# A change to a kernel

A Trainium2 kernel in raw Bass. Each change is traced through the code before it is run; then its result is given, and at the end why.

## The inputs

From the reference program:

~~~python
D_MODEL = 1024
BATCH = 1
SEQ = 1024
DEPTH = 1
DEC_BATCH = 8
DEC_SEQ = 8
PAST_LEN = 8192
PAGE_SIZE = 128
N_META = 16
CHUNK = 64
CONV_W = 4
GDN_HEADS = 4
GDN_DK = 128
GDN_DV = 128
SSD_HEADS = 8
SSD_P = 64
SSD_N = 128
SSD_GROUPS = 2
GDN_QK = GDN_HEADS * GDN_DK
GDN_V = GDN_HEADS * GDN_DV
SSD_INNER = SSD_HEADS * SSD_P
SSD_BC = SSD_GROUPS * SSD_N
MIX_WIDTH = GDN_V + SSD_INNER
GDN_CONV_DIM = 2 * GDN_QK + GDN_V
SSD_CONV_DIM = SSD_INNER + 2 * SSD_BC
IN_DIM = GDN_CONV_DIM + GDN_V + 2 * GDN_HEADS + SSD_INNER + SSD_CONV_DIM + SSD_HEADS
N_EGROUPS = 4
E_PER_GROUP = 8
N_EXPERTS = N_EGROUPS * E_PER_GROUP
TOP_K = 2
D_EXPERT = D_MODEL // 2
MOE_BLOCK = 128
DEEPNORM_ALPHA = (2 * DEPTH) ** 0.25
DEEPNORM_BETA = (8 * DEPTH) ** -0.25
EPS = 1e-6
kernel_name = 'hymba_gdn_ssd_hmoe_step'
~~~

The reference program's inputs, by name, type and shape:

~~~text
x_prompt: float32 [1, 1024, 1024]
x_sample: float32 [8, 8, 1024]
state_gdn: float32 [1, 8, 4, 128, 128]
state_gdn_conv: float32 [1, 8, 3, 1536]
state_ssd: float32 [1, 8, 8, 64, 128]
state_ssd_conv: float32 [1, 8, 3, 1024]
meta_tokens: float32 [16, 1024]
w_in: float32 [1, 1024, 3600]
gdn_conv_w: float32 [1, 4, 1536]
gdn_a_log: float32 [1, 4]
gdn_dt_bias: float32 [1, 4]
gdn_norm_w: float32 [1, 128]
ssd_conv_w: float32 [1, 4, 1024]
ssd_conv_b: float32 [1, 1024]
ssd_a_log: float32 [1, 8]
ssd_dt_bias: float32 [1, 8]
ssd_d: float32 [1, 8]
ssd_norm_w: float32 [1, 512]
w_out: float32 [1, 1024, 1024]
ln1_g: float32 [1, 1024]
ln1_b: float32 [1, 1024]
router_g: float32 [1, 1024, 4]
router_e: float32 [1, 1024, 32]
w1: float32 [1, 32, 1024, 512]
w3: float32 [1, 32, 1024, 512]
w2: float32 [1, 32, 512, 1024]
ln2_g: float32 [1, 1024]
ln2_b: float32 [1, 1024]
~~~

## The kernel

This version passes the check below. Parts that the changes do not touch are left out, as marked.

~~~python
from contextlib import ExitStack
import numpy as np
import concourse.bass as bass
from concourse import mybir
F32 = mybir.dt.float32
I32 = mybir.dt.int32
ALU = mybir.AluOpType
ACT = mybir.ActivationFunctionType
AX = mybir.AxisListType.X
P = 128
D = 1024
KT = D // P
META, SEQ = 16, 1024
SB, SL = 8, 8
TP = META + SEQ
TS = SB * SL
T = TP + TS
C = 104
NT = TP // C
NTT = NT + 1
GH, DK = 4, 128
SH, SP_, SN, SG = 8, 64, 128, 2
NH = GH + SH
CT = 20
CW = 4
E, EG, EPG = 32, 4, 8
DE = 512
BLK = 128
NBMAX = (2 * T) // BLK + E
ALPHA = 2.0 ** 0.25
EPS = 1e-6
NS = 3
TN = T // NS
LEVELS = 7
SLEVELS = 3
BETA, EGAM, EREV, NBEG, DT, DTE = 0, 4, 16, 28, 32, 40
NCF = 48
START = dict.fromkeys((
# ... lines 39 to 45 stand in the diff
    out = [same & (k <= m), same & (k > m)]
    for level in range(LEVELS):
        b = 2 ** level
        out.append(same & (k // (2 * b) == m // (2 * b)) & (k // b % 2 == 0) & (m // b % 2 == 1))
    return np.stack(out, 1).astype(np.float32)
def constants():
    c = {}
    c["c_masks"] = masks(C, C)
    c["c_smasks"] = masks(TS, SL)
    c["c_ident"] = np.eye(P, dtype=np.float32)
    seq = np.arange(TS) // SL
    c["c_seqrow"] = np.broadcast_to((seq[None, None, :] == np.arange(SB)[None, :, None]), (P, SB, TS)).astype(np.float32)
    c["c_seqcol"] = (seq[:, None] == np.arange(SB)[None, :]).astype(np.float32)
    valid = np.ones((C, NTT), np.float32)
# ... lines 60 to 65 stand in the diff
    c["c_before"] = (k < m).astype(np.float32)
    return c
def program(nc, a):
    ctx = ExitStack()
    with ctx:
        sem_names = {}
        starts = {}
        def sem(*names):
            for n in names:
                sem_names[n] = nc.alloc_semaphore(name=n)
                starts[n] = START.get(n.rstrip("01"), START.get(n, 0))
# ... lines 77 to 85 left out
        S = sem_names
        def sb(name, shape, dt=F32):
            return ctx.enter_context(nc.sbuf_tensor("sb_" + name, shape, dt))
# ... lines 89 to 91 left out
        ones = sb("ones", [P, P])
        mhalf = sb("mhalf", [P, 32])
# ... lines 94 to 100 left out
        lnrow = sb("lnrow", [P, 2, D])
# ... lines 102 to 117 left out
        bank = [ctx.enter_context(nc.psum_tensor(f"bank{i}", [P, 512], F32)) for i in range(8)]
        PE, DVE = nc.tensor, nc.vector
        def bc(ap, *shape):
            return ap.unsqueeze(len(shape) - 1).broadcast_to(list(shape))
        def bc1(ap, *shape):
            return ap.unsqueeze(1).broadcast_to(list(shape))
        A = Arena()
# ... lines 125 to 141 left out
        sem("p_const", "p_x", "p_tap", "p_ones", "h_mm", "h_cp", "h_v", "h_a", "h_gam")
        for r in range(NW):
            sem(*[f"{n}{r}" for n in ("p_w", "p_mm", "p_raw", "p_conv", "p_exp", "p_one", "p_rec", "p_silu", "p_store", "p_state", "p_past")])
# ... lines 145 to 149 left out
        with nc.Block() as block:
            @block.sync
            def _(sp_):
# ... lines 153 to 163 left out
                sp_.dma_start(lnrow[:], a["ln_rows"][:, 0:2, :]).then_inc(S["p_const"], 16)
                def load(j, r):
                    sp_.wait_ge(S[f"p_mm{r}"], j + 1)
                    sp_.dma_start(wring[r], a["w_conv"][bass.ds(NW * j + r, 1)].rearrange("c p k m -> (c p) k m")).then_inc(S[f"p_w{r}"], 16)
                def store(j, r):
                    n = NW * j + r
                    sp_.wait_ge(S[f"p_raw{r}"], j + 2)
                    sp_.dma_start(a["o_pconv"][:, bass.ds(n, 1), :].rearrange("p c s -> p (c s)"), raw[r][:, TP:PADT]).then_inc(S[f"p_state{r}"], 16)
                    sp_.dma_start(a["o_sconv"][:, bass.ds(n, 1), :, :].rearrange("p c b s -> p (c b) s"), sample_part(raw[r], SL, CW - 1)).then_inc(S[f"p_state{r}"], 16)
# ... lines 173 to 189 left out
            def _(act):
                for k in range(KT):
                    act.dma_start(xT[:, k, :], a["xT"][:, k, :]).then_inc(S["p_x"], 16)
                act.wait_ge(S["h_mm"], 1)
                act.activation(sm[:], bank[7][0:C, 0:NTT * 16].rearrange("p (t c) -> p t c", c=16), ACT.Copy).then_inc(S["h_cp"], 1)
                act.wait_ge(S["h_v"], 2)
                act.activation(sp[1], sp[1], ACT.Exp, scale=-1.0).then_inc(S["h_a"], 1)
                act.activation(coef[:, :, BETA:BETA + GH], sm[:, :, 0:GH], ACT.Exp, scale=-1.0).then_inc(S["h_a"], 1)
                act.activation(sp[3], halog.unsqueeze(1).broadcast_to([P, NTT, NH])[0:C], ACT.Exp).then_inc(S["h_a"], 1)
                act.wait_ge(S["h_v"], 3)
                act.activation(sp[2], sp[4], ACT.Ln).then_inc(S["h_a"], 1)
                act.wait_ge(S["h_gam"], 1)
                act.activation(coef[:, 0:NT, EGAM:EGAM + NH], bank[0][0:C, 0:NT * NH].rearrange("p (t c) -> p t c", c=NH), ACT.Exp).then_inc(S["h_a"], 1)
                act.activation(coef[:, 0:NT, EREV:EREV + NH], bank[1][0:C, 0:NT * NH].rearrange("p (t c) -> p t c", c=NH), ACT.Exp).then_inc(S["h_a"], 1)
                act.activation(gend[:], bank[2][:, 0:NT * NH].rearrange("p (t c) -> p t c", c=NH), ACT.Exp).then_inc(S["h_a"], 1)
                act.activation(coef[0:TS, NT, EGAM:EGAM + NH], bank[3][0:TS, 0:NH], ACT.Exp).then_inc(S["h_a"], 1)
                act.activation(coef[0:TS, NT, EREV:EREV + NH], bank[4][0:TS, 0:NH], ACT.Exp).then_inc(S["h_a"], 1)
                act.activation(sgend[:], bank[5][:, 0:SB * NH].rearrange("p (t c) -> p t c", c=NH), ACT.Exp).then_inc(S["h_a"], 1)
                with act.Fori(0, CT // NW) as j:
                    for r in range(NW):
                        act.wait_ge(S[f"p_mm{r}"], j + 2)
                        act.wait_ge(S[f"p_past{r}"], j + 1)
                        b0 = 3 * r
                        done = CW - 1
                        act.activation(raw[r][:, done:done + TN], bank[b0][:, 0:TN], ACT.Copy)
                        act.activation(raw[r][:, done + TN:done + 2 * TN], bank[b0 + 1][:, 0:TN], ACT.Copy)
                        act.activation(raw[r][:, done + 2 * TN:PADT], bank[b0 + 2][:, 0:TP - 2 * TN], ACT.Copy)
                        act.activation(sample_part(raw[r], CW - 1, SL), bank[b0 + 2][:, TP - 2 * TN:TN].rearrange("p (b s) -> p b s", b=SB), ACT.Copy).then_inc(S[f"p_raw{r}"], 1)
                        act.wait_ge(S[f"p_conv{r}"], j + 1)
                        act.activation(eneg[r], acc[r], ACT.Exp, scale=-1.0).then_inc(S[f"p_exp{r}"], 1)
            @block.tensor
            def _(pe):
                pe.wait_ge(S["p_const"], 16 * 12)
                pe.wait_ge(S["p_x"], 16 * KT)
                pe.wait_ge(S["p_ones"], 2)
                for t in range(NTT):
                    n = C if t < NT else TS
                    for k in range(KT):
                        last = pe.matmul(bank[7][0:n, 16 * t:16 * t + 16], xT[:, k, C * t:C * t + n], wsm[:, k, :],
                                         start=(k == 0), stop=(k == KT - 1))
                last.then_inc(S["h_mm"], 1)
                pe.wait_ge(S["h_v"], 6)
                g10 = gdec[:, 0:NT, :].rearrange("p t c -> p (t c)")
                pe.matmul(bank[0][0:C, 0:NT * NH], mask[:, INC, :], g10, start=True, stop=True)
                pe.matmul(bank[1][0:C, 0:NT * NH], mask[:, GT, :], g10, start=True, stop=True)
                pe.matmul(bank[2][:, 0:NT * NH], ones[0:C, :], g10, start=True, stop=True)
                pe.matmul(bank[3][0:TS, 0:NH], smask[:, INC, :], gdec[0:TS, NT, :], start=True, stop=True)
                pe.matmul(bank[4][0:TS, 0:NH], smask[:, GT, :], gdec[0:TS, NT, :], start=True, stop=True)
                pe.matmul(bank[5][:, 0:SB * NH], ones[0:TS, :], sgm.rearrange("p b c -> p (b c)"), start=True, stop=True).then_inc(S["h_gam"], 1)
                pe.wait_ge(S["h_a"], 10)
                with pe.Fori(0, CT // NW) as j:
                    for r in range(NW):
                        pe.wait_ge(S[f"p_w{r}"], 16 * j + 16)
                        pe.wait_ge(S[f"p_raw{r}"], j + 1)
                        for s in range(NS):
                            for k in range(KT):
                                last = pe.matmul(bank[3 * r + s][:, 0:TN], wring[r][:, k, :], xT[:, k, TN * s:TN * s + TN],
                                                 start=(k == 0), stop=(k == KT - 1))
                        last.then_inc(S[f"p_mm{r}"], 1)
# ... lines 249 to 317 left out
        A = Arena()
# ... lines 319 to 348 left out
        at = A(C, GH, C)
        bt = [A(C, GH, C) for _ in range(2)]
        qkm = A(C, GH, C)
        cbd = A(C, SH, C)
        th = A(C, 2, 512)
# ... lines 354 to 368 left out
        rstd = A(C, 4)
        x1 = A(C, D)
        x1T = mixT
        zero = A(P, P)
# ... lines 373 to 380 left out
        sem("z_st", "m_const", "m_zero", "l_cv", "l_xt", "l_xr", "x1_st", "lv_bt", "lv_y", "lv_ysb", "lv_z", "lv_x", "s_misc")
# ... lines 382 to 577 left out
        def tile_vector(e, i, n1, sample):
# ... lines 579 to 607 left out
            e.tensor_tensor(kh, k2, bc(rp[0:n, 0:4], n, GH, DK), ALU.mult).then_inc(S["khat"], 1)
            e.wait_ge(S["khat"], n1)
            e.tensor_tensor(kb[0:n], kh, bc(cf[0:n, BETA:BETA + GH], n, GH, DK), ALU.mult).then_inc(S["kb"], 1)
# ... lines 611 to 615 left out
            last.then_inc(S["cbd"], 1)
            e.wait_ge(S["kkqk_ps"], n1 + 1)
            e.tensor_tensor(at[0:n, :, 0:n], bank[4][0:n, 0:GH * n].rearrange("p (h n) -> p h n", n=n), dm[0:n, 0:GH, 0:n], ALU.mult).then_inc(S["at"], 1)
            e.tensor_tensor(qkm[0:n, :, 0:n], bank[5][0:n, 0:GH * n].rearrange("p (h n) -> p h n", n=n), dm[0:n, 0:GH, 0:n], ALU.mult).then_inc(S["qkm"], 1)
            e.wait_ge(S["at"], n1 + 1)
            e.tensor_tensor(bt[0][0:n, :, 0:n], at[0:n, :, 0:n], bc1(mk[0:n, LV, 0:n], n, GH, n), ALU.mult).then_inc(S["a0"], 1)
# ... lines 622 to 649 left out
            e.tensor_tensor(o3, bank[6][0:n, :].rearrange("p (h d) -> p h d", h=GH), bc(cf[0:n, EGAM:EGAM + GH], n, GH, DK), ALU.mult).then_inc(S["o1"], 1)
# ... lines 651 to 660 left out
            e.tensor_tensor(y3, bank[2][0:n, :].rearrange("p (h d) -> p h d", h=SH), bc(cf[0:n, EGAM + GH:EGAM + NH], n, SH, SP_), ALU.mult).then_inc(S["y1"], 1)
# ... lines 662 to 687 left out
            e.tensor_scalar(os_[0:n, 4:6], os_[0:n, 4:6], 1.0 / (4 * 256), EPS, ALU.mult, ALU.add).then_inc(S["osm"], 1)
# ... lines 689 to 692 left out
            e.tensor_tensor(o3, o3, bc(op_[0:n, 0:4], n, GH, DK), ALU.mult).then_inc(S["on"], 1)
            yg = y[0:n].rearrange("p (g d) -> p g d", g=SG)
            e.tensor_tensor(yg, yg, bc(op_[0:n, 4:6], n, SG, 256), ALU.mult).then_inc(S["s_misc"], 1)
# ... lines 696 to 710 left out
            e.bn_aggr(mv[0:n], st6[0:n].rearrange("p a b -> p (a b)")).then_inc(S["mv"], 1)
            e.wait_ge(S["mv"], n1)
            e.tensor_scalar(rstd[0:n, 0:1], mv[0:n, 1:2], EPS, None, ALU.add).then_inc(S["mve"], 1)
            e.wait_ge(S["rstd"], n1)
            e.scalar_tensor_tensor(rstd[0:n, 2:3], mv[0:n, 0:1], -1.0, rstd[0:n, 1:2], ALU.mult, ALU.mult).then_inc(S["nmr"], 1)
            e.wait_ge(S["xg"], n1 + 1)
            e.wait_ge(S["x1_st"], 16 * i + 16)
            e.tensor_tensor(x1[0:n], x1[0:n], lnrow[0:n, 1, :], ALU.add).then_inc(S["x1"], 1)
            e.wait_ge(S["lg_ps"], n1)
            if sample:
                e.tensor_scalar(rlog[0:n, NT, :], bank[3][0:n, 0:EG + E], 1.0, None, ALU.mult).then_inc(S["rlog"], 1)
            else:
                e.tensor_scalar(rlog[:, bass.ds(i, 1), :].rearrange("p t c -> p (t c)"), bank[3][0:n, 0:EG + E], 1.0, None, ALU.mult).then_inc(S["rlog"], 1)
        def tile_gpsimd(e, i, n1, sample):
# ... lines 725 to 727 left out
            e.wait_ge(S["d_ps"], i + 1)
            e.tensor_tensor(gm[0:n, :, 0:n], bc1(mk[0:n, INC, 0:n], n, NH, n), bc(cg[0:n], n, NH, n), ALU.mult).then_inc(S["gm"], 1)
            e.wait_ge(S["rse"], n1)
            e.tensor_tensor(rp[0:n], rs[0:n], mhalf[0:n, 0:8], ALU.pow).then_inc(S["rp"], 1)
# ... lines 732 to 735 left out
            e.tensor_tensor(xdt[0:n], x3, bc(cf[0:n, DT:DT + SH], n, SH, SP_), ALU.mult).then_inc(S["xdt"], 1)
            e.tensor_tensor(xdte[0:n], x3, bc(cf[0:n, DTE:DTE + SH], n, SH, SP_), ALU.mult).then_inc(S["xdte"], 1)
            e.wait_ge(S["dexp"], n1)
            e.tensor_tensor(dm[0:n, :, 0:n], dm[0:n, :, 0:n], bc1(mk[0:n, INC, 0:n], n, NH, n), ALU.mult).then_inc(S["dm"], 1)
            e.wait_ge(S["khat"], n1)
            e.tensor_tensor(kgn[0:n], khat[0:n], bc(cf[0:n, NBEG:NBEG + GH], n, GH, DK), ALU.mult).then_inc(S["kgn"], 1)
            e.tensor_tensor(kd[0:n], khat[0:n], bc(cf[0:n, EREV:EREV + GH], n, GH, DK), ALU.mult).then_inc(S["kd"], 1)
            e.wait_ge(S["at"], n1 + 1)
            for l in range(1, nl + 1):
# ... lines 745 to 750 left out
                e.tensor_tensor(bt[l % 2][0:n, :, 0:n], at[0:n, :, 0:n], bc1(mk[0:n, LV + l, 0:n], n, GH, n), ALU.mult).then_inc(S["lv_bt"], 1)
            if not sample:
                e.wait_ge(S["qs_ps"], n1 + 1)
                e.wait_ge(S["u_ps"], n1)
                e.tensor_tensor(St, St, bc(ge[:, 0:GH], P, GH, DK), ALU.mult).then_inc(S["sdec"], 1)
            e.wait_ge(S["xdte"], n1 + 1)
            e.tensor_tensor(x3, x3, bc(srow[0:n], n, SH, SP_), ALU.mult).then_inc(S["y3"], 1)
            e.wait_ge(S["sz"], n1)
            e.tensor_tensor(sz[0:n, 0, :], sz[0:n, 0, :], hrow[0:n, 0, :], ALU.mult).then_inc(S["sza"], 1)
            if not sample:
                e.wait_ge(S["ys_ps"], n1 + 1)
                e.tensor_tensor(Ht.rearrange("p (h d) -> p h d", h=SH), Ht.rearrange("p (h d) -> p h d", h=SH), bc(ge[:, GH:NH], P, SH, SP_), ALU.mult).then_inc(S["hdec"], 1)
# ... lines 763 to 765 left out
            e.tensor_tensor(op_[0:n, 0:6], os_[0:n, 0:6], mhalf[0:n, 0:6], ALU.pow).then_inc(S["opw"], 1)
            e.wait_ge(S["s_misc"], 4 * n1)
            e.tensor_tensor(mixed[0:n, 1, :], y[0:n], hrow[0:n, 1, :], ALU.mult).then_inc(S["mixb"], 1)
            e.wait_ge(S["mve"], n1)
            e.tensor_tensor(rstd[0:n, 1:2], rstd[0:n, 0:1], mhalf[0:n, 0:1], ALU.pow).then_inc(S["rstd"], 1)
            e.wait_ge(S["xn"], n1)
            e.wait_ge(S["x1_st"], 16 * i + 16)
            e.wait_ge(S["x1t_ps"], i + 1)
            e.tensor_tensor(x1[0:n], res[0:n], lnrow[0:n, 0, :], ALU.mult).then_inc(S["xg"], 1)
        sem("ss_in", "sh_in", "ss_wm", "ss_qm", "ss_cm", "ss_um", "ss_ps", "ss_dec", "ss_new", "sh_xm", "sh_ps", "sh_dec", "sh_new", "p_out")
        Ss = A(P, SB, GH, DK)
        um = [t[0:TS, 0:SB * DK].rearrange("p (b d) -> p b d", b=SB) for t in (gm.rearrange("p h n -> p (h n)"), x1)]
        xm = cv.rearrange("p c n -> p (c n)")[0:TS, 0:SB * 256].rearrange("p (b d) -> p b d", b=SB)
        cmk = A(P, SG, SB, TS)
# ... lines 780 to 846 left out
                    last = e.tensor_tensor(d, d, bank[4 if s == 0 else 7][:].rearrange("p (b d) -> p b d", b=2), ALU.add)
                last.then_inc(S["sh_new"], 1)
        def sample_gpsimd(e, n1, n):
# ... lines 850 to 856 stand in the diff
                if h == 0:
                    e.wait_ge(S["qs_ps"], n1 + 1)
                    e.wait_ge(S["u_ps"], n1)
                    for b in range(SB):
                        last = e.tensor_tensor(Ss[:, b], Ss[:, b], bc(sgend[:, b, 0:GH], P, GH, DK), ALU.mult)
                    last.then_inc(S["ss_dec"], 1)
            for g in range(SG):
                if g:
                    e.wait_ge(S["sh_ps"], 2)
                e.tensor_tensor(xm, bc1(xdte[0:n, 4 * g:4 * g + 4, :].rearrange("p h d -> p (h d)"), n, SB, 256), bc(seqcol[:], n, SB, 256), ALU.mult).then_inc(S["sh_xm"], 1)
# ... lines 867 to 873 left out
        with nc.Block() as block:
            @block.sync
            def _(e):
                for k in range(KT):
# ... lines 878 to 880 left out
                e.dma_start(srow, a["ssd_d"]).then_inc(S["m_const"], 16)
                for k in range(KT):
# ... lines 883 to 891 stand in the diff
                    e.dma_start(cv, a["d_conv"][bass.ds(i, 1)].rearrange("t p c n -> (t p) c n")).then_inc(S["l_cv"], 16)
                    e.wait_ge(S["z_ps"], i + 1)
                    e.dma_start(xTs, a["xT"][:, :, bass.ds(i * C, C)]).then_inc(S["l_xt"], 16)
                    e.wait_ge(S["xg"], i + 1)
# ... lines 896 to 901 stand in the diff
                e.dma_start(cv[:, :, 0:TS], a["d_sconv"]).then_inc(S["l_cv"], 16)
                e.wait_ge(S["z_ps"], NT + 1)
                e.dma_start(xTs[:, :, 0:TS], a["xT"][:, :, TP:T]).then_inc(S["l_xt"], 16)
                e.wait_ge(S["xg"], NT + 1)
                e.dma_start(res[0:TS], a["xr"][TP:T, :]).then_inc(S["l_xr"], 16)
# ... lines 907 to 909 left out
                e.dma_start(a["o_pssd"], Ht).then_inc(S["p_out"], 16)
                e.wait_ge(S["z_ps"], NT + 2)
# ... lines 912 to 924 stand in the diff
                e.wait_ge(S["m_zero"], 1)
                with e.Fori(0, NT) as i:
                    n1 = e.snap(i + 1)
                    tile_tensor(e, i, n1, False)
                tile_tensor(e, NT, NT + 1, True)
            @block.scalar
            def _(e):
                with e.Fori(0, NT) as i:
                    n1 = e.snap(i + 1)
                    tile_scalar(e, i, n1, False)
                tile_scalar(e, NT, NT + 1, True)
            @block.vector
            def _(e):
                e.memset(zero, 0.0)
                e.memset(St, 0.0)
                e.memset(Ht, 0.0).then_inc(S["m_zero"], 1)
                e.wait_ge(S["m_const"], 16 * (2 * KT + 3))
                e.wait_ge(S["m_zero"], 1)
                with e.Fori(0, NT) as i:
                    n1 = e.snap(i + 1)
                    tile_vector(e, i, n1, False)
                e.wait_ge(S["gm"], NT + 1)
                e.wait_ge(S["l_cv"], 16 * NTT)
                for g in range(SG):
                    last = e.tensor_tensor(cmk[:, g], bc1(cv[:, 18 + g, 0:TS], P, SB, TS), seqrow[:], ALU.mult)
                last.then_inc(S["ss_cm"], 1)
                tile_vector(e, NT, NT + 1, True)
            @block.gpsimd
            def _(e):
                e.wait_ge(S["m_const"], 16 * (2 * KT + 3))
                with e.Fori(0, NT) as i:
                    n1 = e.snap(i + 1)
                    tile_gpsimd(e, i, n1, False)
                tile_gpsimd(e, NT, NT + 1, True)
# ... lines 959 to 965 stand in the diff
        s3 = [A(C, NTT, EPG) for _ in range(6)]
        g4 = [A(C, NTT, EG) for _ in range(4)]
        col = [A(C, NTT) for _ in range(10)]
        el = A(C, NTT, E)
        oh32 = [A(C, NTT, E) for _ in range(3)]
        tot = [A(P, NTT, E) for _ in range(3)]
        row = [A(P, E) for _ in range(5)]
        cmp_ = A(1, NBMAX, E)
        bexp = A(1, NBMAX)
# ... lines 975 to 977 left out
        rowi = sb("rowi", [P, E], I32)
        pint = sb("pint", [C, 2 * NTT], I32)
# ... lines 980 to 985 stand in the diff
            return t.rearrange("p t (g e) -> p t g e", g=EG)
        begin()
        with nc.Block() as block:
# ... lines 989 to 995 stand in the diff
                e.wait_ge(S["r_sub"], 1)
                e.activation(g4[1], g4[1], ACT.Exp).then_inc(S["r_exp"], 1)
                e.wait_ge(S["r_sub"], 2)
# ... lines 999 to 1012 stand in the diff
                done = [0]
                def step(ins):
                    done[0] += 1
                    ins.then_inc(S["r_v"], 1)
                    e.wait_ge(S["r_v"], done[0])
                def first_max(out, x, n, width, m, work):
                    step(e.tensor_reduce(m, x, AX, ALU.max))
                    step(e.tensor_tensor(work, x, bc(m, C, NTT, width), ALU.is_equal))
                    step(e.tensor_tensor(work, work, bc1(desc[:, 0:width], C, NTT, width), ALU.mult))
# ... lines 1022 to 1028 stand in the diff
                e.tensor_tensor(g4[0], g4[0], bc(valid, C, NTT, EG), ALU.mult).then_inc(S["r_sub"], 1)
                e.wait_ge(S["r_exp"], 1)
                e.wait_ge(S["r_sub"], 1)
                step(e.tensor_reduce(col[2], g4[1], AX, ALU.add))
                step(e.reciprocal(col[2], col[2]))
                step(e.tensor_tensor(t4(el), t4(le), bc(g4[0], C, NTT, EG, EPG), ALU.mult))
# ... lines 1035 to 1051 left out
                src, dst, s_ = 0, 1, 1
                while s_ < NTT:
                    e.tensor_copy(tot[dst][:, 0:s_, :], tot[src][:, 0:s_, :])
                    step(e.tensor_tensor(tot[dst][:, s_:, :], tot[src][:, s_:, :], tot[src][:, 0:NTT - s_, :], ALU.add))
                    src, dst, s_ = dst, src, 2 * s_
# ... lines 1057 to 1070 left out
                pff, bff = pf.rearrange("p j t -> p (j t)"), bf.rearrange("p j t -> p (j t)")
                step(e.tensor_copy(desti[:], flat))
                step(e.tensor_scalar(pint[:], desti[:], BLK - 1, None, ALU.bitwise_and))
                step(e.tensor_copy(pff, pint[:]))
# ... lines 1075 to 1090 stand in the diff
        w3 = A(P, KT, DE)
        w2 = A(P, DE // P, D)
        xg = A(P, D)
        xgT = A(P, KT, P)
        th = A(P, DE)
        hm = A(P, DE)
# ... lines 1097 to 1103 stand in the diff
                return e.value_load(table[0:1, 0:1], min_val=E - 1, max_val=NBMAX - 1)
            @block.sync
            def _(e):
                last = last_block(e)
                def expert(b):
                    return e.value_load(table[0:1, bass.ds(b + 1, 1)], min_val=0, max_val=E - 1)
                def load(dst, src, ex, name):
                    half = dst.shape[1] // 2
                    rows = src.shape[1] // 2
                    for s in range(2):
                        e.dma_start(dst[:, s * half:(s + 1) * half, :],
                                    src[bass.ds(ex, 1), s * rows:(s + 1) * rows, :].rearrange("x (k p) n -> p (x k) n", p=P)).then_inc(S[name], 16)
# ... lines 1116 to 1118 left out
                e.wait_ge(S["e_h1"], 1)
                load(w1, a["w1"], ex1, "w1_in")
                e.wait_ge(S["e_h3"], 2)
                load(w3, a["w3"], ex1, "w3_in")
                load(w2, a["w2"], ex0, "w2_in")
                with e.Fori(1, last) as b:
# ... lines 1125 to 1127 left out
                    e.wait_ge(S["e_h1"], b1)
                    load(w1, a["w1"], ex, "w1_in")
                    e.wait_ge(S["e_h3"], b1 + 1)
                    load(w3, a["w3"], ex, "w3_in")
                    e.wait_ge(S["e_out"], b + 1)
                    load(w2, a["w2"], now, "w2_in")
                ex = expert(last)
                e.wait_ge(S["e_out"], last + 1)
                load(w2, a["w2"], ex, "w2_in")
# ... lines 1137 to 1146 stand in the diff
                def x_transpose(b):
                    e.wait_ge(S["e_x"], 16 * (b + 1))
                    e.wait_ge(S["e_xT"], b + 1)
                    for k in range(KT):
                        mm = e.transpose(bank[2 + k // 4][:, (k % 4) * P:(k % 4 + 1) * P], xg[:, k * P:(k + 1) * P], ident[:])
                    mm.then_inc(S["e_xT_ps"], 1)
# ... lines 1153 to 1157 left out
                def h_transpose(b):
                    e.wait_ge(S["e_hm"], b + 2)
                    e.wait_ge(S["e_hT"], b + 1)
                    for k in range(DE // P):
                        mm = e.transpose(bank[4][:, k * P:(k + 1) * P], hm[:, k * P:(k + 1) * P], ident[:])
                    mm.then_inc(S["e_hT_ps"], 1)
                def down(b):
                    e.wait_ge(S["w2_in"], 32 * (b + 1))
                    e.wait_ge(S["e_hT"], b + 2)
                    e.wait_ge(S["e_eo"], b + 1)
# ... lines 1168 to 1170 left out
                    mm.then_inc(S["e_out"], 1)
                x_transpose(0)
                e.wait_ge(S["e_xT"], 2)
# ... lines 1174 to 1176 left out
                with e.Fori(1, last + 1) as b:
                    b1 = e.snap(b + 1)
                    e.wait_ge(S["e_xT"], b1 + 1)
                    e.wait_ge(S["e_hm"], b + 1)
# ... lines 1181 to 1187 left out
                e.wait_ge(S["e_st"], 16 * (last + 1) + 16)
            @block.scalar
            def _(e):
                last = last_block(e)
                def x_copy(b):
                    e.wait_ge(S["e_xT_ps"], b + 2)
                    e.wait_ge(S["e_h3"], b + 1)
                    for s in range(2):
                        copy = e.activation(xgT[:, 4 * s:4 * s + 4, :].rearrange("p k n -> p (k n)"), bank[2 + s][:], ACT.Copy)
                    copy.then_inc(S["e_xT"], 1)
                def tanh(b):
                    e.wait_ge(S["e_h1"], b + 1)
                    e.wait_ge(S["e_s"], b + 1)
                    e.activation(th, bank[0][:], ACT.Tanh, scale=0.5).then_inc(S["e_th"], 1)
                def h_copy(b):
                    e.wait_ge(S["e_hT_ps"], b + 2)
                    e.wait_ge(S["e_out"], b + 1)
# ... lines 1205 to 1216 stand in the diff
                with e.Fori(1, last + 1) as b:
                    b1 = e.snap(b + 1)
                    bm = e.snap(b - 1)
# ... lines 1220 to 1226 left out
            def _(e):
                last = last_block(e)
                def take(b):
                    e.wait_ge(S["e_x"], 16 * b)
                    e.wait_ge(S["e_xT_ps"], b + 1)
                    e.tensor_scalar(idx[:], slot[:, bass.ds(b, 1)], 1.0, None, ALU.mult).then_inc(S["e_idx"], 1)
                def gate(b):
                    e.wait_ge(S["e_th"], b + 1)
                    e.wait_ge(S["e_hT_ps"], b + 1)
                    e.scalar_tensor_tensor(hm, th, 1.0, bank[0][:], ALU.add, ALU.mult).then_inc(S["e_s"], 1)
# ... lines 1237 to 1366 stand in the diff
    w = f["w_in"][0]
    qkv, z_a, b_a, a_a, z_b, xbc, dt_b = np.split(w, np.cumsum([1536, 512, GH, GH, 512, 1024]), axis=1)
    def kp(m):
# ... lines 1370 to 1397 left out
def kernel(**inputs):
# ... lines 1399 to 1402 left out
    aps = {n: nc.dram_tensor(n, v.shape, mybir.dt.from_np(v.dtype), kind="ExternalInput").ap() for n, v in arrays.items()}
    aps.update({n: nc.dram_tensor(n, s, F32, kind="ExternalOutput").ap() for n, s in OUTPUTS.items()})
    aps.update({n: nc.dram_tensor(n, s, F32, kind="Internal").ap() for n, s in SCRATCH.items()})
# ... lines 1406 to 1416 left out
~~~

## The check

Each version is built for the chip and then run in the instruction-level simulator with its race detector on. The run must end, and the outputs must be finite and agree with the reference within bounds. A version can fail by a data race, a semaphore race, a deadlock, NaN or inf, wrong values, a read of memory that it has not written, or a refusal by the build. The simulator fills memory that was never written with NaN and refuses most reads of bytes that still belong to an earlier tile.

## Change 1, to the kernel above

~~~diff
--- before.py
+++ after.py
@@ -39,7 +39,7 @@
     "at", "c_g", "c_sum", "cbd", "d_ps", "e_eo", "e_h3", "e_hT", "e_hT_ps", "e_hm", "e_out", "e_s", "e_xT",
     "e_xT_ps", "gm", "h_ps", "hdec", "hnew", "kd", "kgn", "kkqk_ps", "mixb", "mt_ps", "o2", "p_mm", "p_raw",
     "qkm", "qs_ps", "rlog", "snew", "x1t_ps", "xdte", "xg", "y1", "y4", "ys_ps", "z_ps"), 1)
-START.update({"c_out": 16, "e_st": 16, "p_state": 32, "p_store": 32, "x1_st": 16})
+START.update({"e_st": 16, "p_state": 32, "p_store": 32, "x1_st": 32})
 def masks(n, block):
     k, m = np.arange(n)[:, None], np.arange(n)[None, :]
     same = k // block == m // block
@@ -60,6 +60,7 @@
     valid[TS:, NT] = 0
     c["c_valid"] = valid
     c["c_tok"] = ((np.arange(C)[:, None] + C * np.arange(NTT)[None, :]) * valid).astype(np.float32)
+    c["c_spare"] = (T + np.arange(P, dtype=np.float32)[:, None] * np.ones((1, 1), np.float32))
     c["c_iota"] = np.broadcast_to(np.arange(P, dtype=np.float32), (P, P)).copy()
     c["c_desc"] = np.broadcast_to(EPG - np.arange(EPG, dtype=np.float32), (C, EPG)).copy()
     k, m = np.arange(C)[:, None], np.arange(C)[None, :]
@@ -850,7 +851,7 @@
             for h in range(GH):
                 e.wait_ge(S["u"], n1)
                 if h == 1:
-                    e.wait_ge(S["x1_st"], 16 * NT + 16)
+                    e.wait_ge(S["x1_st"], 32 * NT + 32)
                 if h >= 2:
                     e.wait_ge(S["ss_ps"], h - 1)
                 e.tensor_tensor(um[h % 2], bc1(u[0:n, h, :], n, SB, DK), bc(seqcol[:], n, SB, DK), ALU.mult).then_inc(S["ss_um"], 1)
@@ -883,9 +884,10 @@
                     e.dma_start(wo[:, k, :], a["w_out"][:, k, :]).then_inc(S["m_const"], 16)
                 e.dma_start(Ss[:], a["state_gdn"]).then_inc(S["ss_in"], 16)
                 e.wait_ge(S["m_zero"], 1)
+                for name in ("d_x1", "d_acc"):
+                    e.dma_start(a[name][T:T + P, :].rearrange("p (s c) -> p s c", c=P),
+                                zero.unsqueeze(1).broadcast_to([P, KT, P])).then_inc(S["z_st"], 16)
                 with e.Fori(0, NT) as i:
-                    e.dma_start(a["d_eo"][bass.ds((E + 2 * i) * BLK, 2 * BLK), :].rearrange("(p r) (s c) -> p (r s) c", r=2, c=P),
-                                zero.unsqueeze(1).broadcast_to([P, 2 * KT, P])).then_inc(S["z_st"], 16)
                     e.wait_ge(S["qs_ps"], i + 1)
                     e.wait_ge(S["ys_ps"], i + 1)
                     e.wait_ge(S["kkqk_ps"], i + 1)
@@ -896,6 +898,7 @@
                     e.dma_start(res, a["xr"][bass.ds(i * C, C), :]).then_inc(S["l_xr"], 16)
                     e.wait_ge(S["x1"], i + 1)
                     e.dma_start(a["d_x1"][bass.ds(i * C, C), :], x1).then_inc(S["x1_st"], 16)
+                    e.dma_start(a["d_acc"][bass.ds(i * C, C), :], x1).then_inc(S["x1_st"], 16)
                 e.wait_ge(S["qs_ps"], NT + 1)
                 e.wait_ge(S["ys_ps"], NT + 1)
                 e.wait_ge(S["kkqk_ps"], NT + 1)
@@ -912,13 +915,14 @@
                 e.dma_start(Hs, a["state_ssd"]).then_inc(S["sh_in"], 16)
                 e.wait_ge(S["x1"], NT + 1)
                 e.dma_start(a["d_x1"][TP:T, :], x1[0:TS]).then_inc(S["x1_st"], 16)
+                e.dma_start(a["d_acc"][TP:T, :], x1[0:TS]).then_inc(S["x1_st"], 16)
                 e.wait_ge(S["ss_new"], 4)
                 e.wait_ge(S["sh_new"], 4)
                 e.dma_start(a["o_sgdn"], Ss[:]).then_inc(S["p_out"], 16)
                 e.dma_start(a["o_sssd"], Hs).then_inc(S["p_out"], 16)
-                e.wait_ge(S["x1_st"], 16 * NTT + 16)
+                e.wait_ge(S["x1_st"], 32 * NTT + 32)
                 e.wait_ge(S["p_out"], 64)
-                e.wait_ge(S["z_st"], 16 * NT)
+                e.wait_ge(S["z_st"], 32)
             @block.tensor
             def _(e):
                 e.wait_ge(S["m_const"], 16 * (2 * KT + 3))
@@ -959,7 +963,9 @@
         next_stage()
         A = Arena()
         ohp = A(C, 2 * NTT, P)
-        ohb = A(C, 2 * NTT, NBMAX)
+        ohb = A(C, 2 * NTT, 3, NBMAX)
+        spare = A(P, 1)
+        unused = A(P, NBMAX)
         iota, tok, valid = A(P, P), A(C, NTT), A(C, NTT)
         before = A(C, C)
         desc = A(C, EPG)
@@ -980,6 +986,7 @@
         desti = sb("desti", [C, 2 * NTT], I32)
         gates = sb("gates", [C, 2, NTT])
         slot = sb("slot", [P, NBMAX + 1])
+        sgate = sb("sgate", [P, NBMAX + 1])
         table = sb("table", [1, 2 + NBMAX], I32)
         sem("r_in", "r_v", "r_sub", "r_exp", "r_pe", "r_done")
         def t4(t):
@@ -989,7 +996,7 @@
             @block.sync
             def _(e):
                 e.dma_start(lnrow[:], a["ln_rows"][:, 2:4, :]).then_inc(S["r_in"], 16)
-                for dst, name in ((iota, "c_iota"), (tok, "c_tok"), (valid, "c_valid"), (before, "c_before"), (desc, "c_desc")):
+                for dst, name in ((iota, "c_iota"), (tok, "c_tok"), (valid, "c_valid"), (before, "c_before"), (desc, "c_desc"), (spare, "c_spare")):
                     e.dma_start(dst, a[name]).then_inc(S["r_in"], 16)
             @block.scalar
             def _(e):
@@ -999,14 +1006,14 @@
                 e.activation(col[3], col[3], ACT.Exp).then_inc(S["r_exp"], 1)
             @block.tensor
             def _(e):
-                e.wait_ge(S["r_in"], 16 * 6)
+                e.wait_ge(S["r_in"], 16 * 7)
                 e.wait_ge(S["r_sub"], 3)
                 ohs = oh32[2].rearrange("p t e -> p (t e)")
                 e.matmul(bank[0][0:C, 0:NTT * E], before, ohs, start=True, stop=True)
                 e.matmul(bank[1][:, 0:NTT * E], ones[0:C, :], ohs, start=True, stop=True).then_inc(S["r_pe"], 1)
                 e.wait_ge(S["r_sub"], 4)
                 for m in range(2 * NTT):
-                    last = e.matmul(bank[2][:, 0:NBMAX], ohp[:, m, :], ohb[:, m, :], start=(m == 0), stop=(m == 2 * NTT - 1))
+                    last = e.matmul(bank[2][:, 0:3 * NBMAX], ohp[:, m, :], ohb[:, m, :, :].rearrange("p a b -> p (a b)"), start=(m == 0), stop=(m == 2 * NTT - 1))
                 last.then_inc(S["r_pe"], 1)
             @block.vector
             def _(e):
@@ -1022,7 +1029,8 @@
                     step(e.tensor_reduce(n, work, AX, ALU.max))
                     step(e.tensor_tensor(out, work, bc(n, C, NTT, width), ALU.is_equal))
                 e.memset(slot[:], 0.0)
-                e.wait_ge(S["r_in"], 16 * 6)
+                e.memset(sgate[:], 0.0)
+                e.wait_ge(S["r_in"], 16 * 7)
                 lg, le = rlog[:, :, 0:EG], rlog[:, :, EG:EG + E]
                 first_max(g4[0], lg, col[1], EG, col[0], g4[2])
                 step(e.tensor_tensor(g4[1], lg, bc(col[0], C, NTT, EG), ALU.subtract))
@@ -1075,16 +1083,22 @@
                 step(e.tensor_scalar(pint[:], desti[:], 7, None, ALU.logical_shift_right))
                 step(e.tensor_copy(bff, pint[:]))
                 step(e.tensor_tensor(ohp, bc1(iota[0:C], C, 2 * NTT, P), bc(pff, C, 2 * NTT, P), ALU.is_equal))
-                step(e.tensor_tensor(ohb, bc1(iota[0:C, 0:NBMAX], C, 2 * NTT, NBMAX), bc(bff, C, 2 * NTT, NBMAX), ALU.is_equal))
+                plain = ohb[:, :, 2, :]
+                step(e.tensor_tensor(plain, bc1(iota[0:C, 0:NBMAX], C, 2 * NTT, NBMAX), bc(bff, C, 2 * NTT, NBMAX), ALU.is_equal))
                 for j in range(2):
-                    last = e.tensor_tensor(ohb[:, j * NTT:(j + 1) * NTT], ohb[:, j * NTT:(j + 1) * NTT], bc(tok, C, NTT, NBMAX), ALU.mult)
+                    half = slice(j * NTT, (j + 1) * NTT)
+                    step(e.tensor_tensor(plain[:, half], plain[:, half], bc(valid, C, NTT, NBMAX), ALU.mult))
+                    e.tensor_tensor(ohb[:, half, 0, :], plain[:, half], bc(tok, C, NTT, NBMAX), ALU.mult)
+                    last = e.tensor_tensor(ohb[:, half, 1, :], plain[:, half], bc(gates[:, j, :], C, NTT, NBMAX), ALU.mult)
                 last.then_inc(S["r_sub"], 1)
                 step(e.tensor_tensor(cmp_, bc1(end[0:1], 1, NBMAX, E), bc(iota[0:1, 0:NBMAX], 1, NBMAX, E), ALU.is_le))
                 step(e.tensor_reduce(bexp, cmp_, AX, ALU.add))
                 step(e.tensor_scalar(table[0:1, 1:1 + NBMAX], bexp, float(E - 1), None, ALU.min))
                 step(e.tensor_scalar(table[0:1, 0:1], end[0:1, E - 1:E], 1.0, None, ALU.subtract))
                 e.wait_ge(S["r_pe"], 2)
-                step(e.tensor_copy(slot[:, 0:NBMAX], bank[2][:, 0:NBMAX]))
+                step(e.tensor_scalar(unused, bank[2][:, 2 * NBMAX:3 * NBMAX], -1.0, 1.0, ALU.mult, ALU.add))
+                step(e.scalar_tensor_tensor(slot[:, 0:NBMAX], unused, spare[:, 0:1], bank[2][:, 0:NBMAX], ALU.mult, ALU.add))
+                step(e.tensor_scalar(sgate[:, 0:NBMAX], bank[2][:, NBMAX:2 * NBMAX], 1.0 / ALPHA, None, ALU.mult))
         next_stage()
         A = Arena()
         w1 = A(P, KT, DE)
@@ -1097,7 +1111,9 @@
         hT = A(P, DE // P, P)
         eo = A(P, D)
         idx = sb("idx", [P, 1], I32)
-        sem("w1_in", "w3_in", "w2_in", "e_idx", "e_x", "e_xT_ps", "e_xT", "e_h1", "e_h3", "e_th", "e_s", "e_hm", "e_hT_ps", "e_hT", "e_out", "e_eo", "e_st", "e_go")
+        oidx = sb("oidx", [P, 1], I32)
+        ogate = A(P, 1)
+        sem("w1_in", "w3_in", "w2_in", "e_idx", "e_x", "e_xT_ps", "e_xT", "e_h1", "e_h3", "e_th", "e_s", "e_hm", "e_hT_ps", "e_hT", "e_out", "e_eo", "e_og", "e_st", "e_go")
         begin()
         with nc.Block() as block:
             def last_block(e):
@@ -1137,10 +1153,20 @@
             @block.gpsimd
             def _(e):
                 last = last_block(e)
-                with e.Fori(1, last + 3) as n:
-                    e.wait_ge(S["e_go"], 1)
+                def gather(n):
                     e.wait_ge(S["e_idx"], n)
                     e.indirect_dma_start(xg, None, a["d_x1"], bass.IndirectOffsetOnAxis(ap=idx[:, 0:1], axis=0)).then_inc(S["e_x"], 16)
+                def scatter(b):
+                    e.wait_ge(S["e_eo"], b + 2)
+                    e.wait_ge(S["e_st"], 16 * b + 16)
+                    e.indirect_dma_start(a["d_acc"], bass.IndirectOffsetOnAxis(ap=oidx[:, 0:1], axis=0), eo, None, compute_op=ALU.add).then_inc(S["e_st"], 16)
+                e.wait_ge(S["e_go"], 1)
+                gather(1)
+                gather(2)
+                with e.Fori(1, last + 1) as b:
+                    gather(b + 2)
+                    scatter(b - 1)
+                scatter(last)
             @block.tensor
             def _(e):
                 last = last_block(e)
@@ -1205,12 +1231,11 @@
                     e.activation(hT.rearrange("p k n -> p (k n)"), bank[4][:], ACT.Copy).then_inc(S["e_hT"], 1)
                 def out_copy(b):
                     e.wait_ge(S["e_out"], b + 2)
+                    e.wait_ge(S["e_og"], b + 1)
                     e.wait_ge(S["e_st"], 16 * b + 16)
                     for s in range(2):
-                        copy = e.activation(eo[:, s * 512:(s + 1) * 512], bank[5 + s][:], ACT.Copy)
+                        copy = e.activation(eo[:, s * 512:(s + 1) * 512], bank[5 + s][:], ACT.Copy, scale=ogate[:, 0:1])
                     copy.then_inc(S["e_eo"], 1)
-                    e.wait_ge(S["e_eo"], b + 2)
-                    e.dma_start(a["d_eo"][bass.ds(b * BLK, BLK), :], eo).then_inc(S["e_st"], 16)
                 x_copy(0)
                 tanh(0)
                 x_copy(1)
@@ -1237,130 +1262,103 @@
                     e.wait_ge(S["e_s"], b + 2)
                     e.wait_ge(S["e_h3"], b + 2)
                     e.tensor_tensor(hm, hm, bank[1][:], ALU.mult).then_inc(S["e_hm"], 1)
+                def mark(b):
+                    e.wait_ge(S["e_st"], 16 * b + 16)
+                    e.tensor_scalar(oidx[:], slot[:, bass.ds(b, 1)], 1.0, None, ALU.mult)
+                    e.tensor_scalar(ogate, sgate[:, bass.ds(b, 1)], 1.0, None, ALU.mult).then_inc(S["e_og"], 1)
                 e.memset(th[0:1, 0:1], 0.0).then_inc(S["e_go"], 1)
                 take(0)
                 take(1)
                 gate(0)
                 with e.Fori(1, last + 1) as b:
                     take(b + 1)
+                    mark(b - 1)
                     gate(b)
+                mark(last)
         next_stage()
         A = Arena()
-        r0 = [A(C, D) for _ in range(2)]
-        r1 = [A(C, D) for _ in range(2)]
-        xa = [A(C, D) for _ in range(2)]
-        yo = [A(C, D) for _ in range(2)]
-        gcol = [A(C, 2) for _ in range(2)]
-        st = [A(C, 2, 6) for _ in range(2)]
-        mv2 = [A(C, 2) for _ in range(2)]
-        rv = [A(C, 4) for _ in range(2)]
-        cidx = [sb(f"cidx{r}", [C, 2], I32) for r in range(2)]
-        names = ("c_idx", "c_r", "c_x", "c_xa", "c_t", "c_sum", "c_st", "c_mv", "c_mve", "c_rstd", "c_nmr", "c_xn", "c_g", "c_y", "c_out")
-        for r in range(2):
-            sem(*[f"{n}{r}" for n in names])
-        sem("c_go")
+        NR = 6
+        acc_ = [A(C, D) for _ in range(NR)]
+        yo = [A(C, D) for _ in range(3)]
+        st = [A(C, 2, 6) for _ in range(NTT)]
+        mv2 = [A(C, 2) for _ in range(NTT)]
+        rv = [A(C, 4) for _ in range(NTT)]
+        sem("c_x", "c_go", "c_st", "c_mv", "c_mve", "c_rstd", "c_nmr", "c_xn", "c_g", "c_y", "c_out")
+        def rows_of(t):
+            return C if t < NT else TS
         begin()
         with nc.Block() as block:
-            def step_vector(e, r, j, j1, t, n):
-                e.wait_ge(S[f"c_sum{r}"], j + 1)
-                if n == C:
-                    for q in range(2):
-                        e.tensor_scalar(gcol[r][:, q:q + 1], gates[:, q, bass.ds(t, 1)], 1.0, None, ALU.mult)
-                        last = e.tensor_scalar(cidx[r][:, q:q + 1], desti[:, bass.ds(t + q * NTT, 1)], 1.0, None, ALU.mult)
-                else:
-                    for q in range(2):
-                        e.tensor_scalar(gcol[r][0:n, q:q + 1], gates[0:n, q, t:t + 1], 1.0, None, ALU.mult)
-                        last = e.tensor_scalar(cidx[r][0:n, q:q + 1], desti[0:n, t + q * NTT:t + q * NTT + 1], 1.0, None, ALU.mult)
-                last.then_inc(S[f"c_idx{r}"], 1)
-            def sums(e, r, j, j1, n):
-                e.wait_ge(S[f"c_r{r}"], 32 * j1)
-                e.wait_ge(S[f"c_xa{r}"], j1)
-                e.wait_ge(S[f"c_idx{r}"], j1)
-                e.scalar_tensor_tensor(xa[r][0:n], r0[r][0:n], gcol[r][0:n, 0:1], xa[r][0:n], ALU.mult, ALU.add).then_inc(S[f"c_t{r}"], 1)
-                e.wait_ge(S[f"c_t{r}"], j1)
-                e.scalar_tensor_tensor(xa[r][0:n], r1[r][0:n], gcol[r][0:n, 1:2], xa[r][0:n], ALU.mult, ALU.add).then_inc(S[f"c_sum{r}"], 1)
-                e.wait_ge(S[f"c_sum{r}"], j1 + 1)
-                for s in range(2):
-                    last = e.bn_stats(st[r][0:n, s, :], xa[r][0:n, s * 512:(s + 1) * 512])
-                last.then_inc(S[f"c_st{r}"], 1)
+            @block.sync
+            def _(e):
+                for t in range(NTT):
+                    n = rows_of(t)
+                    if t >= NR:
+                        e.wait_ge(S["c_g"], t - NR + 1)
+                    e.dma_start(acc_[t % NR][0:n], a["d_acc"][t * C:t * C + n, :]).then_inc(S["c_x"], 16)
+            @block.vector
+            def _(e):
+                e.memset(rv[0][0:1, 3:4], 0.0).then_inc(S["c_go"], 1)
+                def stats(t):
+                    n = rows_of(t)
+                    e.wait_ge(S["c_x"], 16 * t + 16)
+                    for s in range(2):
+                        last = e.bn_stats(st[t][0:n, s, :], acc_[t % NR][0:n, s * 512:(s + 1) * 512])
+                    last.then_inc(S["c_st"], 1)
+                    e.wait_ge(S["c_go"], 1)
+                    e.wait_ge(S["c_st"], t + 1)
+                    e.bn_aggr(mv2[t][0:n], st[t][0:n].rearrange("p a b -> p (a b)")).then_inc(S["c_mv"], 1)
+                    e.wait_ge(S["c_mv"], t + 1)
+                    e.tensor_scalar(rv[t][0:n, 0:1], mv2[t][0:n, 1:2], EPS / ALPHA ** 2, None, ALU.add).then_inc(S["c_mve"], 1)
+                def shift(t):
+                    n = rows_of(t)
+                    e.wait_ge(S["c_rstd"], t + 1)
+                    e.scalar_tensor_tensor(rv[t][0:n, 2:3], mv2[t][0:n, 0:1], -1.0, rv[t][0:n, 1:2], ALU.mult, ALU.mult).then_inc(S["c_nmr"], 1)
+                def finish(t):
+                    n = rows_of(t)
+                    e.wait_ge(S["c_g"], t + 1)
+                    e.tensor_tensor(yo[t % 3][0:n], yo[t % 3][0:n], lnrow[0:n, 1, :], ALU.add).then_inc(S["c_y"], 1)
+                for t in range(NTT + 2):
+                    if t < NTT:
+                        stats(t)
+                        shift(t)
+                    if t >= 2:
+                        finish(t - 2)
+            @block.gpsimd
+            def _(e):
                 e.wait_ge(S["c_go"], 1)
-                e.wait_ge(S[f"c_st{r}"], j1)
-                e.bn_aggr(mv2[r][0:n], st[r][0:n].rearrange("p a b -> p (a b)")).then_inc(S[f"c_mv{r}"], 1)
-                e.wait_ge(S[f"c_mv{r}"], j1)
-                e.tensor_scalar(rv[r][0:n, 0:1], mv2[r][0:n, 1:2], EPS, None, ALU.add).then_inc(S[f"c_mve{r}"], 1)
-                e.wait_ge(S[f"c_rstd{r}"], j1)
-                e.scalar_tensor_tensor(rv[r][0:n, 2:3], mv2[r][0:n, 0:1], -1.0, rv[r][0:n, 1:2], ALU.mult, ALU.mult).then_inc(S[f"c_nmr{r}"], 1)
-                e.wait_ge(S[f"c_g{r}"], j1 + 1)
-                e.tensor_tensor(yo[r][0:n], yo[r][0:n], lnrow[0:n, 1, :], ALU.add).then_inc(S[f"c_y{r}"], 1)
-            def gathers(e, r, j1, n):
-                e.wait_ge(S["c_go"], 1)
-                e.wait_ge(S[f"c_idx{r}"], j1)
-                e.indirect_dma_start(r0[r][0:n], None, a["d_eo"], bass.IndirectOffsetOnAxis(ap=cidx[r][0:n, 0:1], axis=0)).then_inc(S[f"c_r{r}"], 16)
-                e.indirect_dma_start(r1[r][0:n], None, a["d_eo"], bass.IndirectOffsetOnAxis(ap=cidx[r][0:n, 1:2], axis=0)).then_inc(S[f"c_r{r}"], 16)
-            def scale(e, r, j, j1, n):
-                e.wait_ge(S[f"c_mve{r}"], j1)
-                e.tensor_tensor(rv[r][0:n, 1:2], rv[r][0:n, 0:1], mhalf[0:n, 0:1], ALU.pow).then_inc(S[f"c_rstd{r}"], 1)
-                e.wait_ge(S[f"c_xn{r}"], j1)
-                e.wait_ge(S[f"c_out{r}"], 16 * j + 16)
-                e.tensor_tensor(yo[r][0:n], xa[r][0:n], lnrow[0:n, 0, :], ALU.mult).then_inc(S[f"c_g{r}"], 1)
-            def acts(e, r, j, j1, n, half):
-                if half == 0:
-                    e.wait_ge(S[f"c_x{r}"], 16 * j1)
-                    e.activation(xa[r][0:n], xa[r][0:n], ACT.Copy, scale=ALPHA).then_inc(S[f"c_xa{r}"], 1)
-                else:
-                    e.wait_ge(S[f"c_nmr{r}"], j1)
-                    e.activation(xa[r][0:n], xa[r][0:n], ACT.Identity, bias=rv[r][0:n, 2:3], scale=rv[r][0:n, 1:2]).then_inc(S[f"c_xn{r}"], 1)
-            ROUNDS = NT // 2
-            @block.sync
-            def _(e):
-                with e.Fori(0, ROUNDS) as j:
-                    j1 = e.snap(j + 1)
-                    for r in range(2):
-                        e.wait_ge(S[f"c_g{r}"], j + 1)
-                        e.dma_start(xa[r], a["d_x1"][bass.ds((2 * j + r) * C, C), :]).then_inc(S[f"c_x{r}"], 16)
-                    for r in range(2):
-                        e.wait_ge(S[f"c_y{r}"], j1)
-                        e.dma_start(a["o_y"][bass.ds((2 * j + r) * C, C), :], yo[r]).then_inc(S[f"c_out{r}"], 16)
-                e.wait_ge(S["c_g0"], ROUNDS + 1)
-                e.dma_start(xa[0][0:TS], a["d_x1"][TP:T, :]).then_inc(S["c_x0"], 16)
-                e.wait_ge(S["c_y0"], ROUNDS + 1)
-                e.dma_start(a["o_y"][TP:T, :], yo[0][0:TS]).then_inc(S["c_out0"], 16)
-                e.wait_ge(S["c_out0"], 16 * (ROUNDS + 1) + 16)
-                e.wait_ge(S["c_out1"], 16 * ROUNDS + 16)
-            @block.gpsimd
-            def _(e):
-                with e.Fori(1, ROUNDS + 1) as j1:
-                    for r in range(2):
-                        gathers(e, r, j1, C)
-                    j = e.snap(j1 - 1)
-                    for r in range(2):
-                        scale(e, r, j, j1, C)
-                gathers(e, 0, ROUNDS + 1, TS)
-                scale(e, 0, ROUNDS, ROUNDS + 1, TS)
+                def rstd(t):
+                    n = rows_of(t)
+                    e.wait_ge(S["c_mve"], t + 1)
+                    e.tensor_tensor(rv[t][0:n, 1:2], rv[t][0:n, 0:1], mhalf[0:n, 0:1], ALU.pow).then_inc(S["c_rstd"], 1)
+                def gain(t):
+                    n = rows_of(t)
+                    e.wait_ge(S["c_xn"], t + 1)
+                    if t >= 3:
+                        e.wait_ge(S["c_out"], 16 * (t - 2))
+                    e.tensor_tensor(yo[t % 3][0:n], acc_[t % NR][0:n], lnrow[0:n, 0, :], ALU.mult).then_inc(S["c_g"], 1)
+                for t in range(NTT + 1):
+                    if t < NTT:
+                        rstd(t)
+                    if t >= 1:
+                        gain(t - 1)
             @block.scalar
             def _(e):
-                with e.Fori(0, ROUNDS) as j:
-                    j1 = e.snap(j + 1)
-                    for half in range(2):
-                        for r in range(2):
-                            acts(e, r, j, j1, C, half)
-                for half in range(2):
-                    acts(e, 0, ROUNDS, ROUNDS + 1, TS, half)
-            @block.vector
-            def _(e):
-                e.memset(rv[0][0:1, 3:4], 0.0).then_inc(S["c_go"], 1)
-                with e.Fori(0, ROUNDS) as j:
-                    j1 = e.snap(j + 1)
-                    for r in range(2):
-                        step_vector(e, r, j, j1, 2 * j + r, C)
-                    for r in range(2):
-                        sums(e, r, j, j1, C)
-                step_vector(e, 0, ROUNDS, ROUNDS + 1, NT, TS)
-                sums(e, 0, ROUNDS, ROUNDS + 1, TS)
+                def put(t):
+                    n = rows_of(t)
+                    e.wait_ge(S["c_y"], t + 1)
+                    e.dma_start(a["o_y"][t * C:t * C + n, :], yo[t % 3][0:n]).then_inc(S["c_out"], 16)
+                for t in range(NTT + 3):
+                    if t < NTT:
+                        n = rows_of(t)
+                        e.wait_ge(S["c_nmr"], t + 1)
+                        e.activation(acc_[t % NR][0:n], acc_[t % NR][0:n], ACT.Identity, bias=rv[t][0:n, 2:3], scale=rv[t][0:n, 1:2]).then_inc(S["c_xn"], 1)
+                    if t >= 3:
+                        put(t - 3)
+                e.wait_ge(S["c_out"], 16 * NTT)
 OUTPUTS = {
     "o_y": (T, D), "o_pgdn": (P, GH, DK), "o_pssd": (P, SH * SP_), "o_pconv": (P, CT, CW - 1),
     "o_sgdn": (P, SB, GH, DK), "o_sssd": (P, SB, SH * SP_), "o_sconv": (P, CT, SB, CW - 1)}
-SCRATCH = {"d_conv": (NT, P, CT, C), "d_sconv": (P, CT, TS), "d_x1": (T, D), "d_eo": ((E + 2 * NT) * BLK, D)}
+SCRATCH = {"d_conv": (NT, P, CT, C), "d_sconv": (P, CT, TS), "d_x1": (T + P, D), "d_acc": (T + P, D)}
 def layouts(i):
     f = {k: np.asarray(v) for k, v in i.items()}
     x = np.concatenate([f["meta_tokens"], f["x_prompt"][0], f["x_sample"].reshape(TS, D)], 0)
~~~

### Trace

1. The diff, hunk by hunk.
- START: `c_out` leaves, `x1_st` goes from 16 to 32.
- `c_spare`, a [128,1] column of T+p.
- `sample_gpsimd`: its `x1_st` wait becomes 32*NT+32.
- Mixer sync: the `d_eo` zeroing goes. Two zero stores fill rows T to T+127 of `d_x1` and `d_acc`. Each tile stores `x1` twice, both on `x1_st`. End waits become 32*NTT+32 and 32.
- Router: `ohb` gains an axis of 3; `spare`, `unused` and `sgate` are new; `r_in` total is 112; the matmul into `bank[2]` widens.
- Experts: `oidx`, `ogate`, `e_og`, `mark`, and a scatter-add into `d_acc`; the gather loop is split.
- Combine stage: rewritten with 6 `acc_` buffers, 3 `yo`, and single semaphores `c_x`, `c_out`.
- SCRATCH: `d_eo` goes, `d_x1` and `d_acc` have T+P rows.

2. Constants: T = 1040+64 = 1104, NT = 10, NTT = 11, NBMAX = 17+32 = 49. The `c_spare` values 1104 to 1231 match `T + P` = 1232 rows. The DRAM destinations fit.

3. Count of `x1_st`. It starts at 32. Tile i issues
`e.dma_start(a["d_x1"][bass.ds(i * C, C), :], x1).then_inc(S["x1_st"], 16)` and the same into `d_acc`. With tiles 0 to i-1 stored, the value is 32+32i. The sample wait 32*10+32 = 352 is exact for ten tiles; the end wait 32*11+32 = 384 is exact for eleven.

4. Who else waits on `x1_st`? Two places that no hunk alters: `tile_gpsimd` before its write of `x1`, and `tile_vector` before its in-place add. Both read `e.wait_ge(S["x1_st"], 16 * i + 16)`. Before the change, start 16 plus 16 per tile made this exact. Now:
- tile 0: wait 16, value 32, nothing stored yet, harmless;
- tile 1: wait 32, needed 64; the starting value alone meets it;
- tile 2: wait 48, needed 96;
- tile 5: wait 96, needed 192;
- tile 10 (sample): wait 176, needed 352.
The wait in tile 1 therefore holds back nothing.

5. Is there another edge from completion of tile 0's two stores to GpSimd's tile 1 write, `e.tensor_tensor(x1[0:n], res[0:n], lnrow[0:n, 0, :], ALU.mult).then_inc(S["xg"], 1)`? Its waits are `xn` >= 2, `x1_st` >= 32 and `x1t_ps` >= 2. The last orders the tensor engine's read of `x1` in tile 0, not the DMA reads. `xn` is fed through `res`, whose tile 1 load the sync engine issues after the tile 0 stores. The sync loop prints no wait on `x1_st`: after the stores it waits on `qs_ps`, `ys_ps`, `kkqk_ps`, then `z_ps`, `xg`. These follow compute, not the stores.

6. Could the shared sync queue supply that edge? The two stores and the later `res` load are on one queue. The Trainium skill's page on DMA says completion is not FIFO per issuing engine and that only the completion semaphore orders. A load's full count does not prove that earlier stores have finished on engines that the load does not use. So tile 1's write of `x1` and the DMA reads of `x1` from tile 0 are unordered. The same holds for the new `d_acc` store, issued last and thus the closest to the write. This suspicion stays open as a fault on the same SBUF bytes.

7. A second effect of the same lines: in tile 2 the wait for 48 lies inside the 32 units that tile 0's two stores add, so either store, or a mixture, can meet it. That is a semaphore ambiguity, but one tile after step 6.

8. Zero rows: `zero` is written by the vector memset, and sync waits `m_zero` >= 1 first. The vector memset of `Ht` carries the increment and comes last on an in-order engine. Final `z_st` 32 equals two stores. Closed.

9. Router. The matmul output is 3*49 = 147 fp32 columns, inside one 512-column bank. `ohb` planes 0, 1 and 2 are all written before `r_sub` rises; the in-place `plain` multiply is fenced by `step`. The `r_in` count is 1+6 = 7 DMAs, 112. `scalar_tensor_tensor` has one PSUM tensor input, `unused` in SBUF and `spare` as a [P,1] scalar. `slot` = token + (1-used)*(T+p), right for both cases, and the spare rows are distinct within a block. `ohb` grows by 22*2*49*4 = 8,624 bytes per partition; the total cannot be formed from the printed allocations.

10. Experts. `e_st` starts at 16. `mark(b)` waits 16b+16, so scatter b-1 has ended before `oidx` changes; `out_copy(b)` waits `e_og` b+1; `scatter(b)` waits `e_eo` b+2 (start 1, plus b+1 copies). Trip 1: gather(3) needs `e_idx` 3, given by take(2), which needs `e_x` 32 from gathers 1 and 2. Then scatter(0). At b = last, gather(last+2) matches take(last+1), and scatter(last) closes. The tensor engine's last wait 16*(last+1)+16 equals the total. Scatters are serialized by `e_st`, which the accumulate rule demands, and the two experts of one token fall in different blocks.

11. Combine values. `sgate` carries 1/ALPHA, and eps becomes EPS/ALPHA**2; layer norm of x1 + out/ALPHA with that eps equals that of ALPHA*x1 + out. Ring of 3: gain(3) waits `c_out` 16, one store.

12. Combine semaphores. Sync issues six loads with no wait, all on `c_x`, and `stats(0)` waits 16. The same skill page warns that two DMAs in flight sharing a semaphore let a later one's completions fill an earlier one's count. Nothing orders load 0 against load 1, so the 16 can be a mixture. The old code kept one semaphore per ring slot. `c_out` has the same shape: put(1) does not wait for put(0) to complete. This is a second, separate fault, of the semaphore kind, in the last stage.

13. Weighing. Step 6 comes first in execution: from mixer tile 1 the required edge is missing on every schedule, since the start value already meets the wait. Steps 7 and 12 follow later. Were the checker to treat one queue as completing in order, steps 6 and 12 would both soften, which is the main route to a pass. The forecast is a data race on `x1` between the tile's stores and the next tile's GpSimd write.

Verdict before the run: it fails with a data race (chance of passing: 9 in 100).

### Result

The version failed with a semaphore race.

~~~text
SemaphoreRace: Pool (I-1886) waits for semaphore $191 x1_st >= 48, which can be met by SP (I-713) (incremented it to 48) and also by SP (I-714) (incremented it to 96): on hardware the wait may pass after either.
~~~

## Why change 1 failed

Another version passed the same check. Against the failing version (the hunks that bear on the fault; 8 others are left out):

~~~diff
--- before.py
+++ after.py
@@ -36,10 +36,10 @@
 BETA, EGAM, EREV, NBEG, DT, DTE = 0, 4, 16, 28, 32, 40
 NCF = 48
 START = dict.fromkeys((
-    "at", "c_g", "c_sum", "cbd", "d_ps", "e_eo", "e_h3", "e_hT", "e_hT_ps", "e_hm", "e_out", "e_s", "e_xT",
+    "at", "cbd", "d_ps", "e_eo", "e_h3", "e_hT", "e_hT_ps", "e_hm", "e_out", "e_s", "e_xT",
     "e_xT_ps", "gm", "h_ps", "hdec", "hnew", "kd", "kgn", "kkqk_ps", "mixb", "mt_ps", "o2", "p_mm", "p_raw",
     "qkm", "qs_ps", "rlog", "snew", "x1t_ps", "xdte", "xg", "y1", "y4", "ys_ps", "z_ps"), 1)
-START.update({"e_st": 16, "p_state": 32, "p_store": 32, "x1_st": 32})
+START.update({"p_state": 32, "p_store": 32, "x1_st": 32})
 def masks(n, block):
     k, m = np.arange(n)[:, None], np.arange(n)[None, :]
     same = k // block == m // block
@@ -715,7 +715,7 @@
             e.wait_ge(S["rstd"], n1)
             e.scalar_tensor_tensor(rstd[0:n, 2:3], mv[0:n, 0:1], -1.0, rstd[0:n, 1:2], ALU.mult, ALU.mult).then_inc(S["nmr"], 1)
             e.wait_ge(S["xg"], n1 + 1)
-            e.wait_ge(S["x1_st"], 16 * i + 16)
+            e.wait_ge(S["x1_st"], 32 * i + 32)
             e.tensor_tensor(x1[0:n], x1[0:n], lnrow[0:n, 1, :], ALU.add).then_inc(S["x1"], 1)
             e.wait_ge(S["lg_ps"], n1)
             if sample:
@@ -770,7 +770,7 @@
             e.wait_ge(S["mve"], n1)
             e.tensor_tensor(rstd[0:n, 1:2], rstd[0:n, 0:1], mhalf[0:n, 0:1], ALU.pow).then_inc(S["rstd"], 1)
             e.wait_ge(S["xn"], n1)
-            e.wait_ge(S["x1_st"], 16 * i + 16)
+            e.wait_ge(S["x1_st"], 32 * i + 32)
             e.wait_ge(S["x1t_ps"], i + 1)
             e.tensor_tensor(x1[0:n], res[0:n], lnrow[0:n, 0, :], ALU.mult).then_inc(S["xg"], 1)
         sem("ss_in", "sh_in", "ss_wm", "ss_qm", "ss_cm", "ss_um", "ss_ps", "ss_dec", "ss_new", "sh_xm", "sh_ps", "sh_dec", "sh_new", "p_out")
@@ -1283,7 +1283,9 @@
         st = [A(C, 2, 6) for _ in range(NTT)]
         mv2 = [A(C, 2) for _ in range(NTT)]
         rv = [A(C, 4) for _ in range(NTT)]
-        sem("c_x", "c_go", "c_st", "c_mv", "c_mve", "c_rstd", "c_nmr", "c_xn", "c_g", "c_y", "c_out")
+        NY = 3
+        sem("c_go", "c_st", "c_mv", "c_mve", "c_rstd", "c_nmr", "c_xn", "c_g", "c_y")
+        sem(*[f"c_x{r}" for r in range(NR)], *[f"c_out{r}" for r in range(NY)])
         def rows_of(t):
             return C if t < NT else TS
         begin()
@@ -1294,13 +1296,13 @@
                     n = rows_of(t)
                     if t >= NR:
                         e.wait_ge(S["c_g"], t - NR + 1)
-                    e.dma_start(acc_[t % NR][0:n], a["d_acc"][t * C:t * C + n, :]).then_inc(S["c_x"], 16)
+                    e.dma_start(acc_[t % NR][0:n], a["d_acc"][t * C:t * C + n, :]).then_inc(S[f"c_x{t % NR}"], 16)
             @block.vector
             def _(e):
                 e.memset(rv[0][0:1, 3:4], 0.0).then_inc(S["c_go"], 1)
                 def stats(t):
                     n = rows_of(t)
-                    e.wait_ge(S["c_x"], 16 * t + 16)
+                    e.wait_ge(S[f"c_x{t % NR}"], 16 * (t // NR) + 16)
                     for s in range(2):
                         last = e.bn_stats(st[t][0:n, s, :], acc_[t % NR][0:n, s * 512:(s + 1) * 512])
                     last.then_inc(S["c_st"], 1)
~~~

The sync engine now adds 32 per tile to `x1_st`: one 16 for the `d_x1` store and one for the `d_acc` store. `tile_gpsimd` and `tile_vector` kept `e.wait_ge(S["x1_st"], 16 * i + 16)`.

From the start value 32, tile 0's stores give 48 and 64, and tile 1's give 80 and 96. Tile 2's wait is 16*2+16 = 48. The first store of tile 0 (I-713) already reaches it, while the intended last store of tile 1 (I-714) brings 96. Those are the two values in the message. That these ids are the two stores is likely, since the message prints no operands.

In the earlier kernel, start 16 plus one store per tile made 48 exactly the full count at tile 2. The repair's `32 * i + 32` asks for 96 there and 64 at tile 1, each the full count, so it cures the fault. The deciding rule is the message's: a wait must not be satisfiable by an increment that it did not count and that is ordered neither after the wait nor after the increments that it counted.

Harm on a chip is unclear. The hazard is a store still reading `x1` when Pool overwrites it. The Trainium skill's DMA page says that when a later descriptor on one engine's queue completes, an earlier one has finished reading. By its divisor rule the 104-row stores and `res` load would share 13 engines. The wait on `l_xr` that would use this is not printed.

The trace in hindsight. Step 7 had the reported race but named tile 0's two stores as the pair. The message pairs tile 0's first store with tile 1's last.

Step 13 ranked it below step 6, which had called the stores and Pool's write "unordered". Step 6 used completion order alone. The hazard is a write after a read, and the same page guarantees, within one engine's queue, that the earlier read has finished; the later `res` load on the sync queue had to be weighed. The run reported no race at tile 1.

A definite fault was missed by steps 1 and 11. `START` still lists `"c_g"` with value 1, but the new `finish` waits `e.wait_ge(S["c_g"], t + 1)`. `finish(9)` asks for 10, so it need not wait for `gain(9)`, and the load at t = 6 passes at once. The passing version drops `"c_g"` from the list.

Step 12's shared `c_x` and `c_out` are also gone there, split by slot. Neither combine fault was reached by the run.

To carry over. When a change adds an increment per trip or reuses a semaphore name, recompute every wait on it, including those outside the diff, from its start value. Before calling a store's source overwritten too early, check whether a later transfer on the same queue and engines already proves the read finished.
